# A change to a kernel

A Trainium2 kernel in Tile. Each change is traced through the code before it is run; then its result is given, and at the end why.

## The inputs

From the reference program:

~~~python
D_MODEL = 1024
BATCH = 1
SEQ = 256
DEPTH = 2
HEAD_DIM = 64
EPS = 1e-6
SWA_Q_HEADS = 8
SWA_KV_HEADS = 2
SWA_GROUP = SWA_Q_HEADS // SWA_KV_HEADS
WINDOW = 128
BLOCK = 128
SWA_WIDTH = SWA_Q_HEADS * HEAD_DIM
KV_WIDTH = SWA_KV_HEADS * HEAD_DIM
SSM_WIDTH = D_MODEL // 2
SSM_GROUP_CH = 16
SSM_GROUPS = SSM_WIDTH // SSM_GROUP_CH
SSM_STATE = 64
DT_MIN = 0.001
DT_MAX = 0.1
EVEN_IN = SWA_WIDTH + 2 * KV_WIDTH + SSM_WIDTH
EVEN_MIX = SWA_WIDTH + SSM_WIDTH
SB_HEADS = D_MODEL // HEAD_DIM
SB_WIDTH = SB_HEADS * HEAD_DIM
SB_BLOCK = 128
D_FF = -(-8 * D_MODEL // (3 * 256)) * 256
N_EVEN = (DEPTH + 1) // 2
N_ODD = DEPTH // 2
DEPTH_2 = 1
M_HEADS = 4
M_HEAD_DIM = 128
M_WIDTH = M_HEADS * M_HEAD_DIM
CONV_W = 4
CHUNK = 128
A_HEADS = 8
A_HEAD_DIM = 64
A_WIDTH = A_HEADS * A_HEAD_DIM
DIL_PATTERNS = ((128, 1), (512, 4), (2048, 16))
N_BUCKETS = 32
MAX_DISTANCE = 2048
MIX_WIDTH = M_WIDTH + A_WIDTH
IN_COLS = 3 * M_WIDTH + 2 * M_HEADS + 3 * A_WIDTH
PEER_HEADS = 8
def setup_inputs(seed=0):
    out = dict(first_inputs(seed))
    for name, value in second_inputs(seed + 1).items():
        if name != "x":
            out[name + "_2"] = value
    return out
def setup_inputs(seed=0):
    import zlib
    import numpy as np
    out = dict(_drawn_inputs(seed))
    spreads = {}
    factors = {'even_norm': 7.186,
     'q_norm': 8.0,
     'k_norm': 8.0,
     'sinks': 4.777,
     'ssm_a_re': 8.0,
     'ssm_b_re': 3.072,
     'ssm_b_im': 3.118,
     'ssm_c_re': 3.052,
     'ssm_c_im': 3.043,
     'ssm_b_glu': 8.0,
     'odd_norm': 4.078,
     'norm1_g_2': 4.67,
     'conv_b_2': 6.433,
     'ig_b_2': 200.0,
     'mh_norm_g_2': 8.0,
     'skip_m_2': 8.0,
     'qn_g_2': 8.0,
     'kn_g_2': 8.0,
     'norm2_g_2': 8.0,
     'w_query_2': 5.814,
     'sub_keys1_2': 5.986,
     'sub_keys2_2': 5.9,
     'expert_u_2': 6.449,
     'expert_v_2': 5.792}
    for name, (base, spread) in spreads.items():
        noise = np.random.default_rng([zlib.crc32(name.encode()), seed]).standard_normal(out[name].shape)
        drawn = base * np.exp(spread * noise) if base else spread * noise
        out[name] = __import__('jax').numpy.asarray(drawn.astype(out[name].dtype))
    for name, factor in factors.items():
        out[name] = (out[name] * factor).astype(out[name].dtype)
    return out
~~~

## The kernel

This version passes the check below. Parts that the changes do not touch are left out, as marked.

~~~python
import math
from contextlib import ExitStack
import numpy as np
import concourse.bass as bass
import concourse.tile as tile
from concourse import mybir
from concourse._compat import with_exitstack
F32 = mybir.dt.float32
F32R = mybir.dt.float32r
BF16 = mybir.dt.bfloat16
I32 = mybir.dt.int32
U32 = mybir.dt.uint32
AF = mybir.ActivationFunctionType
OP = mybir.AluOpType
# ... lines 15 to 45 left out
def tile_kernel(ctx: ExitStack, tc: tile.TileContext, x, w, eu, ev, pp, cst, rows, ifb, wif, bias, wqk, subk, out, stage=99, dbg=None):
# ... lines 47 to 49 left out
    V = nc.vector
# ... lines 51 to 55 left out
    def cp(o, i):
        return A.activation(o, i, AF.Copy)
    def tt(o, a, b, op, e=None):
        return (e or V).tensor_tensor(o, a, b, op=op)
    def mul(o, a, b, e=None):
        return tt(o, a, b, OP.mult, e)
    def add(o, a, b, e=None):
        return tt(o, a, b, OP.add, e)
    def sub(o, a, b, e=None):
        return tt(o, a, b, OP.subtract, e)
# ... lines 66 to 68 left out
        return (e or V).tensor_scalar(o, a, s1, s2, op0=op0, op1=op1)
    def stt(o, a, s, b, op0, op1, **k):
        return V.scalar_tensor_tensor(o, a, s, b, op0=op0, op1=op1, **k)
    consts = ctx.enter_context(tc.tile_pool(name="consts", bufs=1))
    acts = ctx.enter_context(tc.tile_pool(name="acts", bufs=1))
    ring = ctx.enter_context(tc.tile_pool(name="ring", bufs=1))
    dram = ctx.enter_context(tc.tile_pool(name="dram", bufs=1, space=DRAM))
    psum = ctx.enter_context(tc.tile_pool(name="psum", bufs=1, space=PSUM))
    def bank(name="mm", bufs=4):
        return psum.tile([128, 512], F32, name=name, tag=name, bufs=bufs)
    class Stream:
        def __init__(self, ap, pool, nraw, tag, nh):
            self.ap, self.pool, self.nraw, self.tag, self.nh = ap, pool, nraw, tag, nh
            self.i = 0
            self.ahead = []
        def prefetch(self, into=None):
            self.ahead.append(self.load(into))
        def next(self):
            return self.ahead.pop(0) if self.ahead else self.load()
        def load(self, into=None):
            r = self.pool.tile([128, 1024], F32, name="raw", tag="raw", bufs=self.nraw)
            S.dma_start(r, self.ap[self.i])
            self.i += 1
            hi, lo = into or (ring.tile([128, 1024], F32R, name=n_, tag=n_, bufs=self.nh) for n_ in ("whi", "wlo"))
            cp(hi, r)
            self.last = sub(lo, r, hi.bitcast(F32))
            return hi, lo
    def split(hi, lo, src, eng_hi="a"):
        if eng_hi == "a":
            cp(hi, src)
        else:
            V.tensor_copy(hi, src)
        sub(lo, src, hi.bitcast(F32))
# ... lines 102 to 150 left out
    def transpose4(srcs, tag="mm"):
        p = bank(tag)
        for i, s_ in enumerate(srcs):
            T.transpose(p[:, i * 128:(i + 1) * 128], s_, ident)
        return p
    def prep(gain, kind, acc=None, chunks=(), bufs=(), table=None):
# ... lines 157 to 159 left out
        half = lambda i: slice(i * 512, (i + 1) * 512)
# ... lines 161 to 165 left out
        def parts(j, hf):
            return [(k, slice(j * 128, (j + 1) * 128), pb[j, hf][:, k % 4 * 128:(k % 4 + 1) * 128]) for k in range(4 * hf, 4 * hf + 4)]
# ... lines 168 to 176 left out
        def chunk_mm(j, hf, i):
            sl = slice(j * 128, (j + 1) * 128)
# ... lines 179 to 184 left out
        def xs(u):
            for j in range(2):
                sl = slice(j * 128, (j + 1) * 128)
# ... lines 188 to 216 left out
        else:
            while len(W.ahead) < n:
# ... lines 219 to 271 left out
    def rows_of(r, at=None, e=G):
# ... lines 273 to 281 left out
        cp(rb, p[:, 0:256])
# ... lines 283 to 293 left out
    def xs_block(n=512, tag="mm", hook=None, ps=None):
        per = 1024 // n
        for u in range(2 if ps else 0, 8 // per):
# ... lines 297 to 300 left out
            for kk in range(per):
                k = u * per + kk
                for j in range(2):
                    sl = slice(j * 128, (j + 1) * 128)
# ... lines 305 to 313 left out
    def out_chunks(acc, os, first, last):
        ws = [W.next() for _ in os]
        for j in range(2):
            sl = slice(j * 128, (j + 1) * 128)
            for i, (oh, ol) in enumerate(os):
                hi, lo = ws[i]
                for hf in range(2):
                    c = slice(hf * 512, (hf + 1) * 512)
# ... lines 322 to 325 left out
    def even_layer(_):
        es = ExitStack()
        sb = es.enter_context(tc.tile_pool(name="sb", bufs=1))
        at = st = sb
# ... lines 330 to 344 left out
        def exp_f32(o, x_):
            ni = st.tile([128, 16], I32, name="eni", tag="eni")
            nf, r_, q_ = (st.tile([128, 16], F32, name=n_, tag=n_) for n_ in ("enf", "er", "eq"))
# ... lines 348 to 350 left out
            V.tensor_copy(nf, ni)
            stt(r_, nf, -0.693359375, r_, OP.mult, OP.add)
            stt(r_, nf, 0.693359375 - math.log(2.0), r_, OP.mult, OP.add)
            ts(sc_, nf, 8388608.0, 127.0 * 8388608.0, OP.mult, OP.add)
            ts(q_, r_, 1.0 / math.factorial(9), None, OP.mult)
            for i_ in range(8, 0, -1):
                stt(q_, q_, 1.0 / math.factorial(i_), r_, OP.add, OP.mult)
# ... lines 358 to 382 left out
        def cmul(orr, oii, ar_, ai_, br_, bi_, shape, e=None):
# ... lines 384 to 396 left out
            sub(orr, t1, t2, e)
# ... lines 398 to 424 left out
        sub(t2, t2, t3)
# ... lines 426 to 430 left out
        for m in (2, 3):
# ... lines 432 to 434 left out
            pu.append(p)
# ... lines 436 to 449 left out
        with tc.issue_after(last_dg[0].ins):
# ... lines 451 to 460 left out
            while n < 64:
# ... lines 462 to 486 left out
        def outer(outs, j0, terms, tags, e):
            bj = lambda t: t[:, :, j0:j0 + LC, None].to_broadcast([128, 16, LC, 16])
            bm = lambda t: t[:, :, None, :].to_broadcast([128, 16, LC, 16])
            for i, (p1_, m1_, p2_, m2_, op) in enumerate(terms):
# ... lines 491 to 493 left out
                elif tags == "wk":
# ... lines 495 to 500 left out
                for h in range(2):
                    hs = slice(h * 64, (h + 1) * 64)
                    tt(outs[i][hs, :, :, h, :], q1[hs], q2[hs], op, e)
# ... lines 504 to 506 left out
        for h in range(2):
            hs = slice(h * 64, (h + 1) * 64)
            G.tensor_copy(cbd[hs, 0, :, h], c_re[hs])
            G.tensor_copy(cbd[hs, 1, :, h], cneg[hs])
        rho_t = sb.tile([128, 16, 64], F32, name="rho_t")
        cp(rho_t, rho[:, :, None].to_broadcast([128, 16, 64]))
# ... lines 513 to 530 left out
    def even_core(sb, r, qp, kvp, ssq, kn_g, sk, bcd, cbd, clr, clr0, clr1, u4, uP, ec, es_, rho_t, dbt):
# ... lines 532 to 539 left out
        at = [{}, {}]
# ... lines 541 to 558 left out
        def heads_T(j):
            js = slice(j * 128, (j + 1) * 128)
# ... lines 561 to 565 left out
            cp(kT[:, js], p[:, :128])
        def scores(j, b):
            n = 128 * (j + 1)
            js = slice(j * 128, (j + 1) * 128)
            per = 4 // (j + 1)
            pb = [bank("acc") for _ in range(2)]
            for a_ in range(2):
                rr = slice(a_ * 64, (a_ + 1) * 64)
# ... lines 574 to 578 left out
        def smax(j, b):
# ... lines 580 to 584 left out
            hs = slice(2 * per * b, 2 * per * (b + 1))
            mx, nm, e8 = (at[j][k][:, hs] for k in ("mx", "nm", "e8"))
            for a_ in range(2):
                V.tensor_reduce(mx[:, a_::2], pb[a_][:, 0:per * n].rearrange("p (i s) -> p i s", i=per), axis=AX.X, op=OP.max)
            stt(nm, mx, -1.0, nsk[:, hs], OP.mult, OP.min)
            add(e8, sk[:, hs], nm)
# ... lines 591 to 612 left out
        def probs_T(j, i):
            pt = sb.tile([128, 8, 128], F32, name="pt", tag="oq%d" % (2 + i))
            for q in range(2):
                p = transpose4([at[j]["sc"][:, 4 * q + k, i * 128:(i + 1) * 128] for k in range(4)], "acc")
                cp(pt[:, 4 * q:4 * q + 4], p.rearrange("p (h t) -> p h t", h=4))
# ... lines 618 to 624 left out
        def out_split(j):
            js = slice(j * 128, (j + 1) * 128)
            split(oh[:, :, js], ol[:, :, js], at[j]["po"].rearrange("p (c t) -> p c t", c=4))
        bct = [[sb.tile([128, 8, 128], F32, name="bct%d%d" % (i, q), tag="oq%d" % (2 * i + q)) for q in range(2)]
               for i in range(2)]
        def inputs_T(q):
            for i in range(2):
                p = transpose4([bcd[i][:, 4 * q + k].rearrange("p j h q -> p (j h q)") for k in range(4)])
                cp(bct[i][q // 2][:, 4 * (q % 2):4 * (q % 2) + 4, :], p.rearrange("p (s n) -> p s n", s=4))
# ... lines 634 to 642 left out
        def taps():
# ... lines 644 to 652 left out
            cp(tk[0], p.rearrange("p (m n) -> p m n", m=4))
        def taps_T():
            p = transpose4([tk[0][:, m] for m in range(4)])
            cp(kt, p.rearrange("p (s n) -> p s n", s=16))
        f2 = lambda t: t.rearrange("p s c -> p (s c)")
        hms = [None, None]
        def scan_ops(half):
            sr = slice(half * 8, half * 8 + 8)
# ... lines 661 to 671 left out
            return [
# ... lines 673 to 677 left out
                lambda: sub(g3, g3, g4),
# ... lines 679 to 683 left out
                lambda: tt(hm[:, 0, :, 1:64], v8(g1), v8(g3), OP.subtract),
                lambda: mul(g1, g2, esf),
                lambda: mul(g3, g4, ecf),
                lambda: tt(hm[:, 1, :, 1:64], v8(g1), v8(g3), OP.add),
            ]
        def run(ops):
            for f in ops:
# ... lines 691 to 711 left out
        def gelu(mp):
            m2 = slice(mp * 2, mp * 2 + 2)
            act(yg[:, m2], yT[:, m2], AF.Gelu_apprx_tanh)
            split(yh[:, m2], yl[:, m2], yg[:, m2])
# ... lines 716 to 773 left out
        acc = out_accum()
# ... lines 775 to 790 left out
        for m in range(4):
# ... lines 792 to 800 left out
            split(soh[:, m], sol[:, m], os_[:, m])
# ... lines 802 to 804 left out
    def ffn(nxt, gain, kind, table=None):
# ... lines 806 to 814 left out
        def gated_unit(pg, pu):
# ... lines 816 to 825 left out
            split(hh, hl, h)
            pend.append((hh, hl))
        for f in range(1, 22):
# ... lines 829 to 836 left out
            if f < 19 or f == 21:
                out_chunks(acc, [pend.pop(0)], f == 1, False)
        bufs = [tuple(sb.tile([128, 1024], F32R, name="%s%d" % (n_, i)) for n_ in ("nwh", "nwl")) for i in range(2)]
# ... lines 840 to 842 left out
    def odd_layer(nxt):
# ... lines 844 to 853 left out
        acc = out_accum()
        pend = None
        for c in range(9):
# ... lines 857 to 867 left out
            if pend is not None:
                cc = c - 1
                po = bank()
                for a in range(2):
                    hc = slice((2 * cc + a) * 64, (2 * cc + a + 1) * 64)
# ... lines 873 to 877 left out
                split(oh, ol, po[:, 0:256])
            if c < 8:
                zs = [bank(), bank()]
                for a in range(2):
                    r = slice(a * 64, (a + 1) * 64)
# ... lines 883 to 887 left out
            if c < 8:
                ws = []
                for a in range(2):
# ... lines 891 to 907 left out
                    ws.append(wt)
                cur = ws
            pend = cur if c < 8 else None
        bufs = [tuple(sb.tile([128, 1024], F32R, name="%s%d" % (n_, i)) for n_ in ("nwh", "nwl")) for i in range(2)]
# ... lines 912 to 914 left out
    def mix2(nxt):
# ... lines 916 to 947 left out
        at = [{}, {}]
# ... lines 949 to 955 left out
        def heads_T(j):
            for which, dst in ((0, aqT), (1, akT)):
                p = transpose4([at[j][which][:, 2 * i:2 * i + 2].rearrange("p a b -> p (a b)") for i in range(4)])
                cp(dst[:, :, j * 128:(j + 1) * 128], p.rearrange("p (c t) -> p c t", c=4))
        def scores(j, half):
# ... lines 961 to 965 left out
            hs = slice(4 * half, 4 * half + 4)
            for i in (2 * half, 2 * half + 1):
                for a in range(2):
                    p = bank("acc")
                    rr = slice(a * 64, (a + 1) * 64)
                    T.matmul(p[:, :n], aqT[rr, i, j * 128:(j + 1) * 128], akT[rr, i, :n], start=True, stop=True)
                    stt(sc[:, 2 * i + a], p[:, :n], 0.125, bias_t[:, 2 * i + a, 256 - n:], OP.mult, OP.add)
            V.tensor_reduce(nm[:, hs], sc[:, hs], axis=AX.X, op=OP.max, negate=True)
        def exps(j, half):
# ... lines 975 to 979 left out
            hs = slice(4 * half, 4 * half + 4)
            for h in range(4 * half, 4 * half + 4):
                act(sc[:, h], sc[:, h], AF.Exp, bias=nm[:, h:h + 1], accum_out=den[:, h:h + 1])
            V.reciprocal(rd[:, hs], den[:, hs])
# ... lines 984 to 986 left out
        def probs_T(j, i):
            pt = wk.tile([128, 8, 128], F32, name="pt", tag="nxn", bufs=2)
            for q in range(2):
                p = transpose4([at[j]["sc"][:, 4 * q + k, i * 128:(i + 1) * 128] for k in range(4)], "acc")
                cp(pt[:, 4 * q:4 * q + 4], p.rearrange("p (h t) -> p h t", h=4))
# ... lines 992 to 1001 left out
        def out_split(j):
            js = slice(j * 128, (j + 1) * 128)
            split(aoh[:, :, js], aol[:, :, js], at[j]["po"].rearrange("p (c t) -> p c t", c=4))
# ... lines 1005 to 1007 left out
        split(wih, wil, wif_r)
# ... lines 1009 to 1025 left out
        def silu(m):
            act(cT[:, m], cy.pop(m), AF.Silu, bias=cvt[:, 16 + m:17 + m])
# ... lines 1028 to 1032 left out
        def gates():
# ... lines 1034 to 1038 left out
            gp.append(p)
# ... lines 1040 to 1050 left out
        def gates_scan():
            stt(ls, fg, 0.0, ab, OP.min, OP.subtract)
            V.tensor_tensor_scan(bcum, reset, ls, 0.0, op0=OP.mult, op1=OP.add)
            sub(ra, ig, bcum)
# ... lines 1055 to 1063 left out
        def gates_col():
            p = bank("acc")
            for i, s_ in enumerate((ra[:, 0:128], ra[:, 128:256], em[:, 0:128], em[:, 128:256], iw, w0)):
                T.transpose(p[:, i * 4:(i + 1) * 4], s_, ident[:4, :4])
# ... lines 1068 to 1072 left out
        def qk(h):
# ... lines 1074 to 1076 left out
            cp(qT[:, h], p[:, 0:256])
# ... lines 1078 to 1092 left out
        def state():
            for hp in range(2):
# ... lines 1095 to 1098 left out
                cp(cst1[:, 2 * hp:2 * hp + 2], p[:, 0:258].rearrange("p (h d) -> p h d", h=2))
        def decay(c):
            t0 = slice(c * 128, (c + 1) * 128)
# ... lines 1102 to 1114 left out
        def chunk(c):
            t0 = slice(c * 128, (c + 1) * 128)
            D = ch[c]["D"]
            ht = sb.tile([128, 4, 129], F32, name="ht", tag="ht", bufs=2)
            for hp in range(2):
# ... lines 1120 to 1124 left out
                if c == 0:
                    cp(ht[:, 2 * hp:2 * hp + 2], p3)
# ... lines 1127 to 1135 left out
        def chunk_norm(c):
# ... lines 1137 to 1141 left out
            tt(dn, dn, col[:, 2 + c], OP.max)
# ... lines 1143 to 1169 left out
        def gated_T(c):
            hn = ch[c]["hn"]
            t0 = slice(c * 128, (c + 1) * 128)
            p = transpose4([hn[:, h * 128:(h + 1) * 128] for h in range(4)])
            split(yh_[:, :, t0], yl_[:, :, t0], p.rearrange("p (c t) -> p c t", c=4))
# ... lines 1175 to 1181 left out
        with tc.manual_schedule(engines={mybir.EngineType.PE, mybir.EngineType.DVE, mybir.EngineType.Activation}):
# ... lines 1183 to 1187 left out
            kp = xs_block(512, "acc", hooks((), (F(lambda: rbs.append(rows_of(r))),)))
# ... lines 1189 to 1198 left out
            p2 = conv_mm()
            silu(1)
            gates()
            heads_T(0)
            heads(1)
            conv(2, p2)
# ... lines 1205 to 1208 left out
            ps = xs_block(512, "mm", hooks((F(silu, 3), F(A.preload_act_table_set, "natural_log_exp_and_others"), F(gates_ev), F(scores, 0, 0)),
# ... lines 1210 to 1214 left out
            ps = xs_block(512, "mm", hooks((F(qk, 0), F(qk, 1), F(gates_col), F(scaled, 0, 1)), (F(qk, 2), F(qk, 3), F(exps, 1, 0)),
# ... lines 1216 to 1219 left out
            ps = xs_block(512, "mm", hooks((F(state), F(decay, 1), F(scaled, 1, 1)), (F(chunk, 0), F(probs_T, 0, 0), F(chunk_norm, 0)),
# ... lines 1221 to 1245 left out
        bufs = [tuple(sb.tile([128, 1024], F32R, name="%s%d" % (n_, i)) for n_ in ("nwh", "nwl")) for i in range(2)]
        nxt = prep("norm2", "ws", acc, [(yh_[:, k], yl_[:, k]) for k in range(1, 4)], bufs)
        es.close()
        return nxt
    def finish_early():
        for j in range(2):
            S.dma_start(out[j * 128:(j + 1) * 128, :], xt[j])
    steps = [even_layer, lambda n: ffn(n, "odd_norm", "xs", "natural_log_exp_and_others"), odd_layer, lambda n: ffn(n, "norm1", "xs"), mix2]
    W_START = [0, 20, 86, 118, 184]
    only = dbg.get("only")
    V.memset(ones, 1.0)
    if only == 5:
        W.i = 216
        steps = []
    elif only is not None:
        W.i = W_START[only]
        nxt = None
        if only:
            nxt = prep(GAINS[only], "xs" if only in (2, 4) else "ws")
            late_consts()
        steps[only](nxt)
        finish_early()
        p1.close()
        return
    if only == 5:
        late_consts()
    nxt = None
    for i, f in enumerate(steps):
        nxt = f(nxt)
        if stage == i + 1:
            finish_early()
            p1.close()
            return
    if only == 5:
        nxt = prep("norm2", "ws")
    rc = consts.tile([128, 2], F32, name="rc")
    G.tensor_copy(rc, nxt[0])
    xd = dram.tile([256, 1024], F32, name="xd")
    for j in range(2):
        S.dma_start(xd[j * 128:(j + 1) * 128, :], xt[j])
    p1.close()
    p2 = ctx.enter_context(tc.tile_pool(name="p2", bufs=1))
    iota = C("iota")
    NB = 2
    EB = 128 // NB
    GS = [None] * NB
    GS[0] = p2.tile([128, EB, 256], F32, name="gs0", tag="gs0")
    g1 = ExitStack()
    p3 = g1.enter_context(tc.tile_pool(name="p3", bufs=1))
    scs = p3.tile([128, 4096], F32, name="scs")
    nh, nl = (p3.tile([128, 8, 256], F32R, name=n_) for n_ in ("nh", "nl"))
    one_p = p3.tile([128, 128], F32, name="one_p")
    dg_p = p3.tile([128, 2, 128], F32, name="dg_p")
    rb_p = p3.tile([128, 256], F32, name="rb_p")
    nf = [p3.tile([128, 256], F32, name="nf%d" % i) for i in range(2)]
    G.memset(one_p, 1.0)
    subk_t = p3.tile([128, 16, 128], F32, name="subk_t")
    S.dma_start(subk_t, subk)
    pkT = p2.tile([128, 5, 256], BF16, name="pkT")
    iota4 = p2.tile([128, 128, 4], BF16, name="iota4")
    V.tensor_copy(iota4, iota[:, :, None].to_broadcast([128, 128, 4]))
    tv = p2.tile([128, 2, 16, 16], F32, name="tv", tag="gb", bufs=2)
    ti = p2.tile([128, 2, 16, 16], U32, name="ti", tag="gb", bufs=2)
    def q_step(m):
        if m < 2:
            p = nxt[1][m]
        else:
            hi, lo = W.next()
            ahead()
            p = bank()
            mm_ws(p[:, :256], hi, lo, 0, 8, xh, xl)
        qT = p3.tile([128, 256], F32, name="pqT", tag="pqT", bufs=5)
        cp(qT, p[:, :256])
        return qT
    def s_step(m, qT):
        p = bank()
        for j in range(2):
            T.matmul(p[:, j * 128:(j + 1) * 128], qT[:, j * 128:(j + 1) * 128], subk_t[:, m], start=True, stop=True)
        sc = scs[:, m * 256:(m + 1) * 256].rearrange("p (j k) -> p j k", j=2)
        for j in range(2):
            act(sc[:, j], p[:, j * 128:(j + 1) * 128], AF.Copy, scale=rc[:, j:j + 1])
# ... lines 1327 to 1345 stand in the diff
        V.tensor_copy(iF, ti[:, j])
        vc = p2.tile([128, 8, 16], F32, name="tvc", tag="tvc", bufs=1)
        ic = p2.tile([128, 8, 16], U32, name="tic", tag="tic", bufs=1)
        st_j[j] = dict(iF=iF, vc=vc, ic=ic)
    def top_b1(j, h):
        v = tv[:, j]
# ... lines 1352 to 1359 stand in the diff
        sub(gt, vc, vc[:, :, 0:1].to_broadcast([128, 8, 16]))
        act(gt, gt, AF.Exp)
        gs = p2.tile([128, 8], F32, name="gsum", tag="gsum", bufs=1)
        V.tensor_reduce(gs, gt, axis=AX.X, op=OP.add)
        V.reciprocal(gs, gs)
        mul(gt, gt, gs[:, :, None].to_broadcast([128, 8, 16]))
        st_j[j]["gt"] = gt
        st_j[j]["e12"] = p2.tile([128, 2, 8, 16], F32, name="e12", tag="e12", bufs=1)
        st_j[j]["qf"] = []
        for i in range(2):
            q = p2.tile([128, 8, 16], U32, name="tq", tag="tq", bufs=1)
            if i == 0:
                V.tensor_scalar(q, ic, 4, None, op0=OP.logical_shift_right)
            else:
                V.tensor_scalar(q, ic, 15, None, op0=OP.bitwise_and)
            qf = p2.tile([128, 8, 16], F32, name="tqf", tag="tqf%d" % i, bufs=1)
            V.tensor_copy(qf, q)
            st_j[j]["qf"].append(qf)
    def top_d0(j, i, h):
        d_ = st_j[j]
        oh = p2.tile([128, 16, 16], F32, name="toh", tag="cand", bufs=2)
        tt(oh, d_["qf"][i][:, h, :, None].to_broadcast([128, 16, 16]), iota[:, None, 0:16].to_broadcast([128, 16, 16]), OP.is_equal)
        mul(oh, oh, d_["iF"][:, 2 * h + i, None, :].to_broadcast([128, 16, 16]), G)
        d_["oh", i, h] = oh
    def top_d1(j, i, h):
        V.tensor_reduce(st_j[j]["e12"][:, i, h], st_j[j].pop(("oh", i, h)), axis=AX.X, op=OP.add)
    def top_e(j):
        d_ = st_j[j]
        p = bank("acc", 4)
        f = lambda t: t.rearrange("p h k -> p (h k)")
        for i, s_ in enumerate((f(d_["e12"][:, 0]), f(d_["e12"][:, 1]), f(d_["gt"]))):
            T.transpose(p[:, i * 128:(i + 1) * 128], s_, ident)
        js = slice(j * 128, (j + 1) * 128)
        V.tensor_copy(pkT[:, 0:2, js], p[:, 0:256].rearrange("p (a t) -> p a t", a=2))
        r = p2.tile([128, 2, 128], F32, name="gres", tag="cand", bufs=2)
        cp(pkT[:, 2, js], p[:, 256:384])
        sub(r[:, 0], p[:, 256:384], pkT[:, 2, js])
        V.tensor_copy(pkT[:, 3, js], r[:, 0])
        sub(r[:, 1], r[:, 0], pkT[:, 3, js])
        V.tensor_copy(pkT[:, 4, js], r[:, 1])
    def u_step(e):
        hi, lo = UW.next()
        ahead()
        p = bank()
        mm_ws(p[:, :256], hi, lo, 0, 8, *((nh, nl) if e < EB else (xh, xl)))
        act(GS[e // EB][:, e % EB], p[:, :256], AF.Gelu)
    def gate_a(t0, b):
        a = p2.tile([128, 3, 2, EB, 4], BF16, name="ga", tag="ga", bufs=2)
        o = p2.tile([128, 2, 128, 4], BF16, name="gb", tag="gb", bufs=2)
        def tb(i, n):
            return pkT[:, i, t0:t0 + 8].rearrange("p (g t) -> p g t", g=2)[:, :, None, :].to_broadcast([128, 2, n, 4])
# ... lines 1411 to 1419 stand in the diff
        for i in range(8):
            for k in range(3):
                T.matmul(p[:, i * EB:(i + 1) * EB], o[:, i // 4, :, i % 4], a[:, k, i // 4, :, i % 4], start=k == 0, stop=k == 2)
        return p
    def gate_mul(t0, b, p):
        g = GS[b][:, :, t0:t0 + 8]
# ... lines 1426 to 1445 stand in the diff
    bg = []
    credit = [0.0]
    def run_bg(slack):
        credit[0] += slack
        while bg and credit[0] >= bg[0][0]:
            c_, f_ = bg.pop(0)
            credit[0] -= c_
            f_()
        if not bg:
            credit[0] = 0.0
    UW = Stream(eu, ring, 4, "u", 3)
    VW = Stream(ev, ring, 4, "u", 3)
    def ahead():
        for st_, n_ in ((W, NW), (UW, 128), (VW, 128)):
            if st_.i < n_:
                st_.prefetch()
                return
    vh = [None, None]
    def v_split(e):
        if e == 0:
            vh[:] = [acts.tile([128, 8, 256], F32R, name=n_, tag=t_) for n_, t_ in (("vh", "xh"), ("vl", "xl"))]
        split(vh[0][:, e % 8], vh[1][:, e % 8], GS[e // EB][:, e % EB])
    with tc.manual_schedule(engines={mybir.EngineType.PE, mybir.EngineType.DVE, mybir.EngineType.Activation}):
        qs = [q_step(m) for m in range(3)]
        for m in range(16):
            if m < 13:
                qs.append(q_step(m + 3))
# ... lines 1473 to 1492 stand in the diff
            for n_, x_ in enumerate(ih):
# ... lines 1494 to 1517 stand in the diff
            if e < 126:
                v_split(e + 2)
            ah, al = vh[0][:, e % 8], vh[1][:, e % 8]
            for j in range(2):
                sl = slice(j * 128, (j + 1) * 128)
# ... lines 1523 to 1529 stand in the diff
        for hf in range(2):
            c = slice(hf * 512, (hf + 1) * 512)
            add(xr[:, c], xr[:, c], acc[j][hf])
            S.dma_start(out[j * 128:(j + 1) * 128, c], xr[:, c])
def _xs(Wm, n=512):
    K, N = Wm.shape
    per = 1024 // n
    return (Wm.reshape(K // (128 * per), per, 128, N // n, n).transpose(3, 0, 2, 1, 4).reshape(-1, 128, 1024))
def _ws(Wm):
    K, M = Wm.shape
    return Wm.reshape(K // 128, 128, M // 128, 128).transpose(2, 1, 0, 3).reshape(M // 128, 128, K)
def _rows(Wm):
    return Wm.reshape(-1, 128, 1024)
def _bucket(d):
    n = np.maximum(d, 1).astype(np.float32)
    large = 16 + (np.log(n / np.float32(16)) / np.float32(np.log(2048 / 16)) * np.float32(16)).astype(np.int32)
    return np.where(d < 16, np.maximum(d, 0), np.minimum(large, 31))
def _consts():
    c = np.zeros((128, NCC), np.float32)
    def put(n, v):
        c[:v.shape[0], CC[n][0]:CC[n][1]] = v
    i, j = np.arange(128)[:, None], np.arange(128)[None, :]
    s = np.arange(256)[None, :]
    d = 128 + i - s
    put("ident", np.eye(128, dtype=np.float32))
    put("swa", np.where((d >= 0) & (d < 128), 0.0, NEG))
    mult = ((d >= 0) & (d <= 128)).astype(np.float64) + ((d >= 0) & (d % 4 == 0)) + ((d >= 0) & (d % 16 == 0))
    put("lnm", np.log(np.maximum(mult, 1)))
    put("negtri", np.where(i >= j, -1.0, 0.0))
    put("mstrict", np.where(i < j, 0.0, NEG))
    put("mincl", np.where(i <= j, 0.0, NEG))
    put("hmask", (i // 16 % 2 == np.arange(2)[None, :]).astype(np.float32))
    put("negone", np.full((128, 128), -1.0))
    put("iota", np.broadcast_to(j, (128, 128)))
    e4 = np.zeros((4, 4, 128), np.float32)
    for h in range(4):
        e4[h, h] = 1
    put("exp4", e4.reshape(4, 512))
    r = np.ones((4, 256), np.float32)
    r[:, [0, 128]] = 0
    put("reset", r)
    return c
def pack(I):
    I = {k: np.asarray(v) for k, v in I.items()}
    g = lambda n: I[n][0]
    cat = np.concatenate
    hp = [h for i in range(4) for h in (i, i + 4)]
    win = g("even_w_in")
    wq = win[:, :512].reshape(1024, 8, 64)[:, hp].reshape(1024, 512)
    wo = g("even_w_out")
    wo_a = wo[:512].reshape(8, 64, 1024)[hp].reshape(512, 1024)
    glu = g("ssm_w_glu").reshape(4, 128, 2, 2, 128).transpose(2, 1, 3, 0, 4).reshape(2, 128, 1024)
    def ffn(L):
        a, b, c = _ws(I["ffn_w_gate"][L]), _ws(I["ffn_w_up"][L]), _rows(I["ffn_w_down"][L])
        u = []
        for f in range(22):
            u += [a[f], b[f]]
            if 1 <= f < 19:
                u.append(c[f - 1])
        return u + list(c[18:])
    od = g("odd_w_in")
    oq, ok, ov = _ws(od[:, :1024]), _ws(od[:, 1024:2048]), _xs(od[:, 2048:])
    oo = _rows(g("odd_w_out"))
    odd = list(ov)
    for c in range(9):
        if c < 8:
            odd += [ok[c], oq[c]]
        if c:
            odd.append(oo[c - 1])
    w2 = g("w_in_2")
    o = w2[:, 0:512], w2[:, 512:1024], w2[:, 1024:1536], w2[:, 1536:1544], w2[:, 1544:2056], w2[:, 2056:2568], w2[:, 2568:3080]
    wo2 = _rows(g("w_out_2"))
    units = (list(_ws(win[:, 768:])) + list(_xs(wq)) + list(_xs(win[:, 512:768], 256))
             + list(_rows(wo_a)) + list(glu) + list(_rows(wo[512:]))
             + ffn(0) + odd + ffn(1)
             + list(_xs(o[4])) + list(_xs(o[5])) + list(_ws(o[0])) + list(_xs(o[1])) + list(_xs(o[6])) + list(_xs(o[2]))
             + list(wo2[4:]) + list(wo2[:4]) + list(_ws(g("w_query_2"))))
    w = np.ascontiguousarray(np.stack(units))
    assert w.shape == (NW, 128, 1024), w.shape
    eu = np.ascontiguousarray(g("expert_u_2").reshape(128, 128, 8, 128).transpose(0, 3, 2, 1)).reshape(128, 128, 1024)
# ... lines 1610 to 1643 left out
def kernel(**inputs):
# ... lines 1645 to 1649 left out
    for name in ORDER:
        a = packed[name]
        arrays[f"in_{name}_dram"] = a
        args.append(nc.dram_tensor(f"in_{name}_dram", a.shape, mybir.dt.from_np(a.dtype), kind="ExternalInput").ap())
# ... lines 1654 to 1658 left out
~~~

## The check

Each version is built for the chip and then run in the instruction-level simulator with its race detector on. The run must end, and the outputs must be finite and agree with the reference within bounds. A version can fail by a data race, a semaphore race, a deadlock, NaN or inf, wrong values, a read of memory that it has not written, or a refusal by the build. The simulator fills memory that was never written with NaN and refuses most reads of bytes that still belong to an earlier tile. Tile gives a tile its slot at its first write; tiles of one tag take their slots in the order in which the code first writes them, while other ready work may be reordered; a deadlock over slots is found when the kernel is built. The race detector takes semaphore waits and drains, with what follows from them, as order. Queue order serves between TensorE's matmuls and transposes, except in the row-tile case below; on another engine it does not order a compute instruction's write after an earlier compute instruction's read, whatever the distance. It also counts as data races, when nothing orders them, two engines on one PSUM bank and 32-partition quadrant, reads included; two matmuls from different row tiles of one tiling mode into one bank and quadrant; and two Pool instructions in which different Q7 cores both read or both write the same 16 partitions, the cores being counted from each operand's start partition. A wait on an engine's compute instruction covers its earlier compute instructions. Most reads of SBUF or PSUM bytes last written under another tensor's name are refused, padding included.

## Change 1, to the kernel above

~~~diff
--- before.py
+++ after.py
@@ -1327,19 +1327,22 @@
         if "s" in dbg:
             for j in range(2):
                 S.dma_start(dbg["s"][j * 128:(j + 1) * 128, m], sc[:, j])
-    def norm_step(k):
+    def norm_a(k):
         f = nf[k % 2]
         add(f, xh[:, k].bitcast(F32), xl[:, k].bitcast(F32))
         mul(f, f, rb_p)
-        split(nh[:, k], nl[:, k], f)
+        cp(nh[:, k], f)
+    def norm_b(k):
+        sub(nl[:, k], nf[k % 2], nh[:, k].bitcast(F32))
     def top16(v_, i_, s_):
-        V.max(v_[:, 0:8], s_)
-        V.max_index(i_[:, 0:8], v_[:, 0:8], s_)
-        V.match_replace(s_, v_[:, 0:8], s_, -3.0e38)
-        V.max(v_[:, 8:16], s_)
-        V.max_index(i_[:, 8:16], v_[:, 8:16], s_)
-    def top_a(m, j):
-        top16(tv[:, j, m], ti[:, j, m], scs[:, m * 256 + j * 128:m * 256 + (j + 1) * 128])
+        return [lambda: V.max(v_[:, 0:8], s_),
+                lambda: V.max_index(i_[:, 0:8], v_[:, 0:8], s_),
+                lambda: V.match_replace(s_, v_[:, 0:8], s_, -3.0e38),
+                lambda: V.max(v_[:, 8:16], s_),
+                lambda: V.max_index(i_[:, 8:16], v_[:, 8:16], s_)]
+    def top_a(m):
+        ops = [top16(tv[:, j, m], ti[:, j, m], scs[:, m * 256 + j * 128:m * 256 + (j + 1) * 128]) for j in range(2)]
+        bg.extend((0.21, f) for pair in zip(*ops) for f in pair)
     st_j = {}
     def top_b0(j):
         iF = p2.tile([128, 16, 16], F32, name="tiF", tag="tiF", bufs=1)
@@ -1352,8 +1355,9 @@
         cand = p2.tile([128, 16, 16], F32, name="cand", tag="cand", bufs=2)
         add(cand, v[:, 2 * h, :, None].to_broadcast([128, 16, 16]), v[:, 2 * h + 1, None, :].to_broadcast([128, 16, 16]), G)
         st_j[j]["cand", h] = cand
-    def top_b2(j, h):
-        top16(st_j[j]["vc"][:, h], st_j[j]["ic"][:, h], st_j[j].pop(("cand", h)).rearrange("p a b -> p (a b)"))
+    def top_b2(j, hs):
+        ops = [top16(st_j[j]["vc"][:, h], st_j[j]["ic"][:, h], st_j[j].pop(("cand", h)).rearrange("p a b -> p (a b)")) for h in hs]
+        return [(0.34, f) for pair in zip(*ops) for f in pair]
     def top_c(j):
         vc, ic = st_j[j]["vc"], st_j[j]["ic"]
         gt = p2.tile([128, 8, 16], F32, name="gt", tag="gt", bufs=1)
@@ -1411,9 +1415,9 @@
         def ib(c, n):
             return iota4[:, c:c + n, :][:, None].to_broadcast([128, 2, n, 4])
         tt(a[:, 2], ib(b * EB, EB), tb(0, EB), OP.is_equal)
+        tt(o, ib(0, 128), tb(1, 128), OP.is_equal)
         for i in range(3):
             mul(a[:, i], a[:, 2], tb(2 + i, EB))
-        tt(o, ib(0, 128), tb(1, 128), OP.is_equal)
         return a, o
     def gate_mm(a, o, pool):
         p = bank(*pool)
@@ -1426,20 +1430,20 @@
         mul(g, g, p[:, 0:8 * EB].rearrange("p (t e) -> p e t", t=8))
     class Gates:
         def __init__(self, b, pool):
-            self.b, self.pool, self.n, self.a, self.p = b, pool, 0, None, None
+            self.b, self.pool, self.n, self.made, self.a, self.p = b, pool, 0, 0, [], []
+        def prime(self):
+            if self.made < 32:
+                self.a.append(gate_a(8 * self.made, self.b))
+                self.made += 1
+        def weigh(self):
+            n, p = self.p.pop(0)
+            gate_mul(8 * n, self.b, p)
         def step(self):
-            b, n = self.b, self.n
-            if n == 0:
-                self.a = gate_a(0, b)
-            p = gate_mm(*self.a, self.pool)
-            if n < 31:
-                self.a = gate_a(8 * (n + 1), b)
-            if n:
-                gate_mul(8 * (n - 1), b, self.p)
-            if n == 31:
-                gate_mul(8 * n, b, p)
-            self.p = p
+            self.p.append((self.n, gate_mm(*self.a.pop(0), self.pool)))
             self.n += 1
+            self.prime()
+            while len(self.p) > (1 if self.n < 32 else 0):
+                self.weigh()
         def until(self, share):
             while self.n < min(32, math.ceil(32 * share)):
                 self.step()
@@ -1473,20 +1477,26 @@
             if m == 1:
                 rows_of(rc, (one_p, dg_p, rb_p))
             s_step(m, qs.pop(0))
-            bg += [(1.05, lambda m=m, j=j: top_a(m, j)) for j in range(2)]
+            if m:
+                top_a(m - 1)
+            if 4 <= m < 12:
+                norm_b(m - 4)
             if 3 <= m < 11:
-                norm_step(m - 3)
-            if m >= 1:
-                run_bg(1.2)
+                norm_a(m - 3)
+            run_bg(1.2)
+        top_a(15)
         for k in range(8):
             G.tensor_copy(xh[:, k], nh[:, k])
             G.tensor_copy(xl[:, k], nl[:, k])
+        gates = [Gates(0, ("acc", 4)), Gates(1, ("mm", 4))]
+        u = [0]
+        due = []
         for j in range(2):
-            bg.append((0.2, lambda j=j: (top_b0(j), top_b1(j, 0))))
-            for h in range(8):
-                if h < 7:
-                    bg.append((0.0, lambda j=j, h=h: top_b1(j, h + 1)))
-                bg.append((1.7, lambda j=j, h=h: top_b2(j, h)))
+            bg.append((0.2, lambda j=j: top_b0(j)))
+            bg.append((0.0, lambda j=j: (top_b1(j, 0), top_b1(j, 1))))
+            for h in range(0, 8, 2):
+                bg.append((0.0, lambda j=j, h=h: bg.__setitem__(slice(0, 0), top_b2(j, (h, h + 1))
+                                                                + ([(0.0, lambda: (top_b1(j, h + 2), top_b1(j, h + 3)))] if h < 6 else []))))
             bg.append((1.0, lambda j=j: top_c(j)))
             ih = [(i, h) for i in range(2) for h in range(8)]
             bg.append((0.35, lambda j=j: top_d0(j, 0, 0)))
@@ -1494,24 +1504,32 @@
                 if n_ < 15:
                     bg.append((0.35, lambda j=j, y_=ih[n_ + 1]: top_d0(j, *y_)))
                 bg.append((0.35, lambda j=j, x_=x_: top_d1(j, *x_)))
-            bg.append((0.3, lambda j=j: top_e(j)))
+            bg.append((0.0, lambda j=j: due.append((u[0] + 2, j))))
         lead = EB + 14
-        gates = Gates(0, ("acc", 4))
         for e in range(128):
+            u[0] = e
             if e == EB:
                 g1.close()
                 p4 = ctx.enter_context(tc.tile_pool(name="p4", bufs=1))
                 GS[1] = p4.tile([128, EB, 256], F32, name="gs1")
             u_step(e)
-            if e < lead:
-                run_bg(1.35 if e < lead - 1 else 1e9)
-            else:
-                gates.until((e - lead + 1) / (124 - lead))
-        gates = Gates(1, ("mm", 4))
-        gates.step()
+            if due and due[0][0] == e:
+                top_e(due.pop(0)[1])
+            if e < lead - 3:
+                run_bg(1.35)
+            elif e == lead - 3:
+                run_bg(1e9)
+            elif e == lead:
+                gates[0].prime()
+            elif e > lead:
+                gates[0].until((e - lead) / (124 - lead))
+        gates[1].prime()
+        gates[1].prime()
         acc = out_accum()
         v_split(0)
+        gates[1].step()
         v_split(1)
+        gates[1].step()
         for e in range(128):
             hi, lo = VW.next()
             ahead()
@@ -1523,7 +1541,7 @@
                 for hf in range(2):
                     c = slice(hf * 512, (hf + 1) * 512)
                     mm_xs(acc[j][hf], ah[:, sl], al[:, sl], hi[:, c], lo[:, c], e == 0, e == 127)
-            gates.until((e + 1) / 60)
+            gates[1].until((e + 1) / 60)
     for j in range(2):
         xr = ring.tile([128, 1024], F32, name="xr", tag="raw", bufs=4)
         S.dma_start(xr, xd[j * 128:(j + 1) * 128, :])
~~~

### Trace

1. Hunks in diff order.
- `norm_step` becomes `norm_a` (sum, scale, `cp` into `nh`) and `norm_b` (`nl`), over `nf[0..1]`.
- `top16` returns five lambdas. `top_a(m)` interleaves two j's and puts ten entries of 0.21 on `bg`.
- `top_b2(j, hs)` returns ten entries of 0.34 for two heads, reading two tiles of tag `cand`.
- `gate_a` moves the `o` compare ahead of the three multiplies (tags `ga`, `gb`).
- `Gates` gets lists `a` and `p`, plus `prime` and `weigh`.
- The m loop puts `top_a(m - 1)` first and splits the norms.
- Stage b runs in head pairs. `top_e` leaves `bg` for a `due` list, two u steps later.
- The e loops prime gates at 78, and prime `gates[1]` twice before the v loop.

2. Norm split. At m=4 `norm_b(0)` reads `nf[0]` and `nh[:, 0]`, then `norm_a(1)` writes `nf[1]`. At m=5 `norm_b(1)` runs before `norm_a(2)` rewrites `nf[0]`. At m=11 `norm_b(7)` is last. All eight chunks are written before `G.tensor_copy(xl[:, k], nl[:, k])`, and the true dependencies are tracked by Tile.

3. `top_a`. The lambdas bind their own `v_, i_, s_` per call of `top16`, so there is no late binding. At m=1 `top_a(0)` reads `scs[:, 0:256]`, written by `s_step(0)`. `top_a(15)` follows the loop. Within one j the order is max, max_index, match_replace, max, max_index, and zip keeps it. The values are sound.

4. Does the expansion inside `bg` keep its order? `bg.pop(0)` precedes `f_()`, and `__setitem__(slice(0, 0), ...)` then puts ten ops and the next `top_b1` pair at the front. The inner lambda sees the outer lambda's own `j` and `h`. For h=0: ops on cand 0 and 1, then `top_b1` for 2 and 3, then the next expansion. Tag `cand` has `bufs=2`, and the pair fills both slots; the next pair is written only after the ten readers in code order. Taken alone, stage b fits.

5. Where does `top_e` land? It allocates `r = p2.tile([128, 2, 128], F32, name="gres", tag="cand", bufs=2)`, a third user of that tag. Formerly it was a `bg` entry between the last `top_d1(j)` and the next j's `top_b0`. Now `due.append((u[0] + 2, j))` delays it while `bg` goes on. The credits decide what is live by then.

6. Credits. m=0: `bg` is empty, so credit is reset to 0. From m=1 to 15 each trip adds 2.1 of work and 1.2 of credit, so `bg` never empties; credit given is 18.0. Stage a totals 160 × 0.21 = 33.6. Each j costs 0.2 + 4 × 10 × 0.34 + 1.0 + 32 × 0.35 = 0.2 + 13.6 + 1.0 + 11.2 = 26.0. So j=0's `due` entry is reached at cumulative 59.6.
After u step e the cumulative credit is 18.0 + 1.35(e + 1). At e=29 it is 58.5; at e=30 it is 59.85. The append happens at e=30, giving `(32, 0)`.

7. What follows in the same `run_bg` at e=30: 0.25 is left. `top_b0(1)` costs 0.2 and runs. The pair `top_b1(1, 0), top_b1(1, 1)` costs 0.0 and runs, writing two `cand` tiles through `G`. The expansion for h=0 costs 0.0 and puts ten ops in front. Credit is 0.05.
At e=31 credit is 1.40, so four ops of 0.34 run: two max and two max_index. Both match_replace, both second max and both second max_index remain.
At e=32 `u_step(32)` runs, then `top_e(due.pop(0)[1])`, ahead of that trip's `run_bg`.

8. Slots at that point. Both `cand` slots belong to j=1's heads 0 and 1, whose six remaining accesses are all VectorE instructions that come later in the code. `gres` gets its slot at its first write, `sub(r[:, 0], p[:, 256:384], pkT[:, 2, js])`, also on VectorE. A slot is freed only after every accessor of its tile, so the `sub` must follow, for instance, head 0's second `max_index`.
Could VectorE be reordered to let those pass? The loop lies within `with tc.manual_schedule(engines={... mybir.EngineType.DVE ...})`, so VectorE is issued in code order and the `sub` stands before those six. The `sub` needs a slot that only instructions behind it on its own queue can release. The cycle closes whatever the timing, as all positions come from Python's credit arithmetic.
Rounding cannot undo it: the margins (0.25 at e=30, 1.40 against 3.4 for ten ops) are far wider. Even if `top_b0` slipped to e=31, the pair would be live at e=32 with fewer ops done.

9. Second due. j=1 ends at cumulative 85.6, e=50 (86.85), so `(52, 1)`; no pair is live then, and `bg` is empty. The equality test misses neither entry, since 32 and 52 differ. `gt` and `e12` with `bufs=1` are safe: `top_c(1)` comes 13.6 credits after the pair starts, well past e=32.

10. Gates. `gates[0].prime()` at e=78 follows both `top_e`, and the last readers of `tv` and `ti`, which share tag `gb`, are already issued. `until` reaches 32 steps at e=124. The two primes of `gates[1]` fill two slots of `ga` and two of `gb`; each `step` consumes one before `prime` makes another. At most two products sit in `p` against four `mm` banks. The last step empties `p`, because the limit becomes 0 at n=32. In `gate_a`, `o` does not depend on the multiplies, so moving it changes no value.

11. Weighing. The gate and norm reshaping closes. The delayed `top_e(0)` asks for a third `cand` tile while two are half read, on an engine with fixed order; this is certain and met when slots are assigned in the build. The forecast is a deadlock over the slots of tag `cand`, before any simulation.

Verdict before the run: it deadlocks (chance of passing: 4 in 100).

### Result

The version deadlocked.

~~~text
DeadlockException: Deadlock detected!
Tile gres_10531 (needed by I-10533, InstTensorTensor from kernel.py::59) is waiting for a slot of tag 'cand' of pool 'p2' (bufs=2); all of that tag's slots are held by cand_10454, cand_10456.
Tile raw_10692 (needed by I-10693, InstDMACopy from kernel.py::90) is waiting for a slot of tag 'raw' (without tag= or offset=, a tile's tag is its name) of pool 'ring' (bufs=4); all of that tag's slots are held by raw_10541, raw_10581, raw_10617, raw_10657.
If the tiles on a line above must be live at the same time, raise bufs= for their tag or give some of them another tag.
  line 1673, in kernel: with tile.TileContext(nc) as tc:
~~~

## Trying a fix

Step 8 found it: gres_10531, needed by I-10533, is top_e(0)'s tile, and cand_10454 and cand_10456 are head pair 0 and 1 of j=1. raw_10692 stalls behind that. The `tag="cand"` of gres is at fault once `due` delays top_e; e12's slot is spent by then.

~~~diff
--- before.py
+++ after.py
@@ -1396,5 +1396,5 @@
         js = slice(j * 128, (j + 1) * 128)
         V.tensor_copy(pkT[:, 0:2, js], p[:, 0:256].rearrange("p (a t) -> p a t", a=2))
-        r = p2.tile([128, 2, 128], F32, name="gres", tag="cand", bufs=2)
+        r = p2.tile([128, 2, 128], F32, name="gres", tag="e12", bufs=1)
         cp(pkT[:, 2, js], p[:, 256:384])
         sub(r[:, 0], p[:, 256:384], pkT[:, 2, js])
~~~

The `sub` into gres now waits only for the TensorE transposes of e12, which stand before it. Both tiles take 1024 bytes per partition, so space is unchanged. e12 of j=1 is first written by its first top_d1, about ten u steps after top_e(0) at e=32, so the single slot passes e12, gres, e12, gres. The norm split, later gates and due entries recount cleanly; only an effect of left-out lines remains as a risk. Chance of passing: 88 in 100.

The patched version passed the check.

The run confirms that the build now gets past the slots and that the check passes; it was not run on a chip. In the forecast, "waits only for the TensorE transposes of e12" is too narrow: the `sub` also reads what `cp(pkT[:, 2, js], p[:, 256:384])` wrote. The patch cures the fault for the check, with the delayed `top_e` kept. It ties the next e12 to the end of gres, which comes earlier in the code anyway.

## Why change 1 failed

The rule, from the check's description, is that a tile gets its slot at its first write; the message shows that this write waits while the tag's slots are held. On an engine kept in code order, that write must not need a slot whose last readers stand behind it. In the kernel before the change, `bg.append((0.3, lambda j=j: top_e(j)))` stood ahead of the next j's `top_b0`, with every `toh` already reduced.

On a chip. The build stops while the instructions are being ordered, so no program exists and nothing reaches a chip.

The trace in hindsight. The forecast was right, and by the cause the message reports. Steps 6 to 8 decided it, and their numbers hold on recount, as do 85.6 and 86.85 for the second entry in step 9.

One detail in step 10 is false: `until` reaches 32 steps at e=123, not e=124, since `math.ceil(32 * 45 / 46)` is already 32. Nothing in the forecast rests on it.

The trace did not foresee the message's second line about `raw`. Its closings on the norm split and gates fit the patched version, which keeps those lines and passed; no separate run tested them.

To carry over. When a change delays a step past other queued work in code whose engine order is fixed by hand, list the tiles of each shared tag that are half read at its new place, and check that its first write does not need a slot that can be released only by instructions behind that write, whether later ones of the same engine or ones of another engine that wait for them.
